# A change to a kernel

A Trainium2 kernel in raw Bass. Each change is traced through the code before it is run; then its result is given, and at the end why.

## The inputs

From the reference program:

~~~python
D_MODEL = 1024
BATCH = 1
SEQ = 1024
DEPTH = 1
DEC_BATCH = 1
DEC_SEQ = 32
PAST_LEN = 512
CHUNK = 64
EPS = 1e-6
NEG_INF = -1e30
Q_BLOCK = 128
A_HEADS = 8
A_DK = 64
A_DV = 2 * A_DK
S_INNER = 2 * D_MODEL
S_HEAD_P = 64
S_HEADS = S_INNER // S_HEAD_P
S_GROUPS = 4
S_HPG = S_HEADS // S_GROUPS
S_STATE = 128
S_CONV = 4
S_CONV_DIM = S_INNER + 2 * S_GROUPS * S_STATE
P_HEADS = 8
P_NKEYS = 128
P_EXPERTS = P_NKEYS * P_NKEYS
P_DKEY = 128
P_TOPK = 16
P_BLOCK = 256
PLE_DIM = 256
C_Q = A_HEADS * 2 * A_DK
C_K = A_HEADS * 2 * A_DK
C_V = A_HEADS * A_DV
C_Z = S_INNER
C_XBC = S_CONV_DIM
C_DT = S_HEADS
C_GATE = 2 * D_MODEL
IN_COLS = C_Q + C_K + C_V + C_Z + C_XBC + C_DT + C_GATE
SPLIT_AT = (C_Q, C_Q + C_K, C_Q + C_K + C_V, C_Q + C_K + C_V + C_Z,
            C_Q + C_K + C_V + C_Z + C_XBC, C_Q + C_K + C_V + C_Z + C_XBC + C_DT)
kernel_name = 'hybrid_diffattn_ssd_peer_stream_step'
~~~

The reference program's inputs, by name, type and shape:

~~~text
x_prompt: float32 [1, 1024, 1024]
x_sample: float32 [1, 32, 1024]
p_prompt: float32 [1, 1, 1024, 256]
p_sample: float32 [1, 1, 32, 256]
cache_k: float32 [1, 1, 512, 8, 2, 64]
cache_v: float32 [1, 1, 512, 8, 128]
state_conv: float32 [1, 1, 3, 3072]
state_ssm: float32 [1, 1, 32, 64, 128]
norm_mix_g: float32 [1, 1024]
w_in: float32 [1, 1024, 10272]
lam_q1: float32 [1, 64]
lam_k1: float32 [1, 64]
lam_q2: float32 [1, 64]
lam_k2: float32 [1, 64]
attn_subln_g: float32 [1, 128]
w_attn_o: float32 [1, 1024, 1024]
conv_w: float32 [1, 4, 3072]
conv_b: float32 [1, 3072]
dt_bias: float32 [1, 32]
a_log: float32 [1, 32]
d_skip: float32 [1, 32]
ssm_norm_g: float32 [1, 2048]
w_ssm_o: float32 [1, 2048, 1024]
w_out: float32 [1, 1024, 1024]
norm_ffn_g: float32 [1, 1024]
peer_wq: float32 [1, 1024, 1024]
peer_k1: float32 [1, 128, 64]
peer_k2: float32 [1, 128, 64]
peer_u: float32 [1, 16384, 1024]
peer_v: float32 [1, 16384, 1024]
norm_ple_g: float32 [1, 1024]
ple_w_gate: float32 [1, 1024, 1024]
ple_w_proj: float32 [1, 256, 1024]
final_norm_g: float32 [1024]
~~~

## The kernel

This version passes the check below. Parts that the changes do not touch are left out, as marked.

~~~python
from contextlib import ExitStack
import numpy as np
import concourse.bass as bass
from concourse import mybir
F32 = mybir.dt.float32
F32R = mybir.dt.float32r
U32 = mybir.dt.uint32
I32 = mybir.dt.int32
ALU = mybir.AluOpType
ACT = mybir.ActivationFunctionType
AX_X = mybir.AxisListType.X
P = 128
D = 1024
DK = D // P
SEQ, DEC, PAST = 1024, 32, 512
T = SEQ + DEC
NPT = SEQ // P
NT = NPT + 1
# ... lines 19 to 21 left out
H = 8
AK = 64
CH = 64
SIN = 2048
SH, SP_, SG, SN = 32, 64, 4, 128
SCONV, SCD = 4, 3072
PH, PNK, PTOP = 8, 128, 16
PSLOT = PH * PTOP
PLE = 256
C_Q, C_K, C_V, C_Z, C_XBC, C_DT, C_G = 0, 1024, 2048, 3072, 5120, 8192, 8224
IN_COLS = 10272
PANEL = 512
# ... lines 34 to 39 stand in the diff
def hold(engine, gate, sem, value):
    engine.wait_ge(sem, value)
    engine.sem_inc(gate, 1)
class Stage:
# ... lines 44 to 53 left out
    def sb(self, name, shape, dt=F32):
        return self.stack.enter_context(self.nc.sbuf_tensor(f"{self.tag}_{name}", shape, dt))
    def ps(self, name, shape, dt=F32):
        return self.stack.enter_context(self.nc.psum_tensor(f"{self.tag}_{name}", shape, dt))
    def sem(self, name):
        self.semaphores.append(self.nc.alloc_semaphore(name=f"{self.tag}_{name}"))
        return self.semaphores[-1]
    def sems(self, name, n):
        return [self.sem(f"{name}{i}") for i in range(n)]
# ... lines 63 to 67 left out
    last = len(left) - 1
# ... lines 69 to 90 left out
def project_convolve_scan(nc, io, dr, c):
    NB, NBS, NST = 6, 5, 4
# ... lines 93 to 99 left out
    PANELS = ([("qk", 0, C_Q, PANEL)] + [("xbc", i * PANEL, C_XBC, PANEL) for i in range(6)]
# ... lines 101 to 104 left out
    FIRST = [sum(UNITS[:p]) + (p > 0) for p in range(len(PANELS) + 1)]
# ... lines 106 to 124 left out
        before = min(max(n - FIRST[XFIRST], 0), 6 * UNITS[XFIRST])
# ... lines 126 to 134 left out
        first, last = RUNS[b]
# ... lines 136 to 144 left out
    with Stage(nc, "proj") as s:
# ... lines 146 to 149 left out
        part, fold = s.sb("part", [P, PANEL]), s.sb("fold", [P, SH])
# ... lines 151 to 156 left out
        bias, alog, skip = s.sb("bias", [P, SH]), s.sb("alog", [P, SH]), s.sb("skip", [P, SH])
        yss, yms, yrr = (s.sb(n, [P, 2]) for n in ("yss", "yms", "yrr"))
        shared, at = s.sb("shared", [P, (NT + 1) * D]), [0]
# ... lines 160 to 162 left out
        def blocks(x, n):
            return x.rearrange("p (k n) -> p k n", n=n)
        xt = blocks(piece(shared, NT * D), D)
        hc = [blocks(piece(shared, 4 * P), P) for i in range(2)]
        at[0] = 0
# ... lines 168 to 170 left out
        rows = [blocks(piece(shared, NT * P), P) for b in range(2)]
        at[0] = 0
# ... lines 173 to 181 left out
        at[0] = 0
# ... lines 183 to 190 left out
        at[0] = 0
        A, L, M = [piece(lead0, GH * P) for b in range(2)], piece(lead0, GH * P), piece(lead0, GH * P)
        at[0] = 0
# ... lines 194 to 198 left out
        bank = [s.ps(f"bank{i}", [P, PANEL])[:] for i in range(NBS)]
# ... lines 200 to 219 left out
        mm_done, evac_done, stored = s.sem("mm_done"), s.sem("evac_done"), s.sems("stored", NST)
# ... lines 221 to 234 left out
        def w_cols(base, n=PANEL):
            return io["w_in"][0].rearrange("(k p) n -> p k n", p=P)[:, :, base:base + n]
        with nc.Block() as block:
# ... lines 238 to 797 left out
            def _(pe):
# ... lines 799 to 946 left out
                for p in range(1, len(PANELS)):
                    pe.wait_ge(w_split, 2 * p + 2)
                    for i, (n, a, b) in enumerate(units(p)):
# ... lines 950 to 975 left out
                        if p == XLAST + 1 and i == 4:
                            pe.wait_ge(tail_kept, 2 * BLOCKS)
# ... lines 978 to 986 stand in the diff
    def groups(n):
        blocks = [(k, P) for k in range(n + 1)] if n < SAMPLE else [(k, P) for k in range(KC)] + [(KC, DEC)]
# ... lines 989 to 999 left out
    with Stage(nc, "attn") as s:
# ... lines 1001 to 1013 left out
        iot = s.sb("iot", [P, SEQ], I32)
        lv = s.sb("lv", [P, 4, AK])
# ... lines 1016 to 1022 stand in the diff
        ob = [s.ps(f"ob{p}", [P, 512]) for p in range(2)]
        dist_i, dist_done = s.sem("dist_i"), s.sem("dist_done")
        lam_in, lam_step, lam_exp = s.sem("lam_in"), s.sem("lam_step"), s.sem("lam_exp")
        head_in, values_in, head_used = s.sems("head_in", 2), s.sems("values_in", 2), s.sems("head_used", 2)
        scored, biased, ntop_done, exp_done = s.sems("scored", 2), s.sems("biased", 2), s.sem("ntop_done"), s.sems("exp_done", 2)
        inv_done, scaled, w_done, slope_done = s.sem("inv_done"), s.sem("scaled"), s.sem("w_done"), s.sem("slope_done")
        turned, turn_out, o_done, o_out, gate = s.sems("turned", 2), s.sems("turn_out", 2), s.sem("o_done"), s.sem("o_out"), s.sem("gate")
# ... lines 1030 to 1043 left out
        with nc.Block() as block:
# ... lines 1045 to 1058 left out
            def _(sp):
                for n, name in enumerate(("lam_q1", "lam_k1", "lam_q2", "lam_k2")):
                    sp.dma_start(lv[:, n, :], io[name].broadcast_to([P, AK])).then_inc(lam_in, 16)
                for b in range(2):
                    sp.sem_inc(stored[b], 64)
                def store(i, b, col):
                    sp.wait_ge(o_out, step_of(i, NTILES * b + NTILES - 1, 3))
# ... lines 1066 to 1072 stand in the diff
                        store(i, b, i * (2 * P) + b * P)
                load_ahead(sp)
# ... lines 1075 to 1195 left out
            def _(pe):
# ... lines 1197 to 1212 left out
                def scores(i, m):
                    b, n = m // NTILES, tile_of(m)
                    for j in range(2):
                        hold(pe, pe_gate, biased[j], step_of(i, m))
                        half = slice(AK * j, AK * j + AK)
                        if n < SAMPLE:
                            W = (n + 1) * P
# ... lines 1220 to 1256 left out
                with pe.Fori(0, H // 2) as i:
                    keys_turned(i, 0)
                    scores(i, 0)
                    for m in range(STEPS + 2):
# ... lines 1261 to 1264 left out
                        if m >= 2:
# ... lines 1266 to 1275 stand in the diff
    SLOTS = 8
    ITS = PSLOT // SLOTS
    HALF = 512
    TILE_ITS = [ITS if t < NPT else ITS * DEC // P for t in range(NT)]
    FIRST = [sum(TILE_ITS[:t]) for t in range(NT + 1)]
    TOTAL = FIRST[NT]
    PAIRS, SEGS = PH // 2, 5
# ... lines 1283 to 1285 left out
    TK, TK_IND, TK_NEG = 29, 13, 23
    LAST = NT - 1
    HEAD_AT = ((2, 0), (2, 4), (3, 0), (3, 4), (4, 0), (4, 4), (5, 0), (5, 4))
    CB, WR = D // P, 3
    NG = len(GROUPS)
    SIZE = [len(g) for g in GROUPS]
    OFF = [sum(SIZE[:g]) for g in range(NG + 1)]
    W = 3 * P + DEC
# ... lines 1294 to 1304 stand in the diff
                if s < 2 and m < 2 * SIZE[g]:
                    units.append(("turn", g, s + 1, m, time + STEP[g] - 1, 1))
# ... lines 1307 to 1325 stand in the diff
    def h2_stores(g):
        return 16 * (OFF[g + 1] - KEPT)
    def mixed(g):
        return ends("out", g, 3, CB - 1)
# ... lines 1330 to 1334 left out
        return sum(rows_of(t) for t in GROUPS[g])
# ... lines 1336 to 1339 left out
    def part_unit(n):
        g, at = divmod(n, 4 * CB)
        return ("part" if at < 3 * CB else "out", g, at // CB, at % CB)
    def gated_part(n):
        return n // (2 * CB), 1 + n // CB % 2, n % CB
    def part_number(g, p, m):
        return (g * 4 + p) * CB + m
    def row_number(g, p, i):
# ... lines 1348 to 1357 stand in the diff
    def due(tile, n):
        if tile == 0:
            return (n - SEGS) // 3 if n >= SEGS else -1
        if tile == LAST:
            return FIRST[tile - 1] + 6 + n * 4 // 9
        if LATE[tile]:
            return FIRST[tile - 1] + 6 + LATE[tile] + n * 3 // SEGS
        return FIRST[tile - 1] + 6 + n * 4 // SEGS
    def segments_at(g):
        return [(tile, n // SEGS, n % SEGS) for tile in range(NT) for n in range(PAIRS * SEGS) if due(tile, n) == g]
    WHOLE = LAST * PSLOT
# ... lines 1369 to 1382 left out
    with Stage(nc, "peer") as s:
        space, taken = s.sb("space", [P, 16960]), [0]
        gall, gsub, keys = s.sb("gall", [P, 3 * CB]), s.sb("gsub", [P, 1]), s.sb("keys", [P, P])
        uv = [s.sb(f"uv{q}", [P, 2 * D]) for q in range(4)]
        def part_of_space(n):
            taken[0] += n
            return space[:, taken[0] - n:taken[0]]
        def blocks(x, n):
            return x.rearrange("p (k n) -> p k n", n=n)
# ... lines 1392 to 1394 left out
        sm = blocks(part_of_space(CB * W), W)
        gt = [part_of_space(W) for b in range(2)]
# ... lines 1397 to 1402 stand in the diff
        hTf = blocks(part_of_space(DK * P), P)
        keys_in, gain_in, att_stored = s.sem("keys_in"), s.sem("gain_in"), s.sems("att_stored", 2)
        w_in, gt_in, row_in = s.sems("w_in", WR), s.sems("gt_in", 2), s.sems("row_in", 2)
# ... lines 1406 to 1418 left out
        def load_ahead(sp):
# ... lines 1420 to 1423 left out
            sp.dma_start(gall[:, CB:3 * CB], io["ssm_norm_g"].rearrange("a (k p) -> p (a k)", p=P), allow_slow_non_contiguous=True).then_inc(gain_in, 16)
            sp.dma_start(gsub[:], io["attn_subln_g"].rearrange("a p -> p a"), allow_slow_non_contiguous=True).then_inc(gain_in, 16)
            for n in range(WR):
# ... lines 1427 to 1434 stand in the diff
        keysT = s.sb("keysT", [P, P])
# ... lines 1436 to 1453 left out
        best, pos = s.sb("best", [P, 2, PTOP]), s.sb("pos", [P, 2, PTOP], U32)
# ... lines 1455 to 1460 stand in the diff
        sb_ = [s.ps(f"sb{q}", [P, 4, P]) for q in range(2)]
# ... lines 1462 to 1481 left out
        o_squared, o_meaned, o_rooted, o_normed = (s.sem(n) for n in ("o_squared", "o_meaned", "o_rooted", "o_normed"))
# ... lines 1483 to 1489 stand in the diff
            else:
                eng.wait_ge(h2_in, 16 * (t - KEPT + 1))
        def source(t):
            return x2f if t < FIN_LATE else x2
        with nc.Block() as block:
            @block.sync
            def _(sp):
# ... lines 1497 to 1532 left out
                def load_weights(n):
# ... lines 1534 to 1540 stand in the diff
                    r, before = rows_of(GROUPS[g][i]), row_of(q - 2)
                    if (g, PART_OF[p], i) == (0, 0, 0):
                        for b in range(2):
                            sp.wait_ge(att_stored[b], 64 * (H // 2 + 1))
                    sp.wait_ge(unit_made, unit_at["turn", before[0], before[1], 2 * before[2] + 1] + 1)
                    sp.dma_start(row[q % 2][0:r, :], row_from(q)).then_inc(row_in[q % 2], 16)
                def load_x(g):
                    sp.wait_ge(unit_made, unit_at["part", g, 2, 0])
                    for i, t in enumerate(GROUPS[g]):
                        r = rows_of(t)
# ... lines 1551 to 1557 stand in the diff
                def store_h2(g, i):
                    t = GROUPS[g][i]
                    r = rows_of(t)
                    sp.wait_ge(h2_done, OFF[g] + i + 1)
                    sp.dma_start(dr["h2"][tokens(t, r), :], x1m[0:r, i, :]).then_inc(h2_stored, 16)
                def load_last_weights():
                    sp.wait_ge(h2_stored, h2_stores(NG - 1))
# ... lines 1565 to 1580 stand in the diff
                            load_x(g)
# ... lines 1582 to 1586 left out
                def finishing(time):
                    if time == FIN_LOAD:
# ... lines 1589 to 1595 stand in the diff
                        if time == base - 2:
# ... lines 1597 to 1627 left out
            def _(pool):
                pool.iota(seq[:], [[1, PTOP]], base=0, channel_multiplier=0).then_inc(seq_done, 1)
                def fetch(t, g, it, k):
                    n, col = g * SLOTS + k, it * SLOTS + k
                    if n >= SLOTS:
                        pool.wait_ge(v_done, handled(n - SLOTS))
# ... lines 1634 to 1639 stand in the diff
                                n, r = OFF[g] + i, rows_of(t)
                                pool.wait_ge(o_meaned, n + 1)
                                pool.tensor_tensor(orr[0:r, :], oms[0:r, :], c.neghalf[0:r, 0:H], ALU.pow).then_inc(o_rooted, 1)
# ... lines 1643 to 1661 left out
            def _(dve):
# ... lines 1663 to 1823 left out
                def out_out(n, g, m):
# ... lines 1825 to 1832 left out
                    x.then_inc(unit_out, 1)
# ... lines 1834 to 1840 stand in the diff
                    dve.tensor_tensor_reduce(scratch, x1m[0:r, i, :], x1m[0:r, i, :], 1.0, 0.0, ALU.mult, ALU.add,
# ... lines 1842 to 1846 left out
                def norm_ffn(g, i):
# ... lines 1848 to 1850 left out
                    if not kept:
# ... lines 1852 to 1860 stand in the diff
                        elif kind == "out" and start + length == time:
# ... lines 1862 to 1886 left out
                def finish(t, part):
                    r, a, d = rows_of(t), t * FIN_ACT, t * FIN_DVE
                    if part == "mean":
                        dve.wait_ge(fin_act, a + 1)
                        mean(t)
                    elif part == "root":
                        dve.wait_ge(fin_act, a + 2)
                        root(t, d + 1)
                    elif part == "out":
                        dve.wait_ge(fin_act, a + 8)
                        if t == LAST - 1:
                            dve.wait_ge(late_embed, 1)
                            dve.tensor_tensor(y[:, 0:HALF], y[:, 0:HALF], emb7[0], ALU.mult).then_inc(half_out, 1)
                            dve.tensor_tensor(y[:, HALF:D], y[:, HALF:D], emb7[1], ALU.mult).then_inc(fin_dve, 1)
                            dve.wait_ge(half_out, 1)
                        else:
                            dve.wait_ge(fin_pe, t * FIN_PE + 6)
                            dve.tensor_tensor(y[0:r, :], y[0:r, :], fo[0:r, :], ALU.mult).then_inc(fin_dve, 1)
                        dve.wait_ge(fin_dve, d + 7)
                        dve.tensor_tensor(y[0:r, :], y[0:r, :], source(t)[0:r, :], ALU.add).then_inc(fin_dve, 1)
                    elif part == "mean of out":
                        dve.wait_ge(fin_act, a + 9)
                        mean(t)
                    else:
                        dve.wait_ge(fin_act, a + 10)
                        root(t, d + 9)
                        dve.wait_ge(fin_dve, d + 14)
                        dve.wait_ge(gfin_in, 16)
                        dve.scalar_tensor_tensor(out=y[0:r, :], in0=y[0:r, :], scalar=fr[0:r, 0:1], in1=gfin[0:r, :],
                                                 op0=ALU.mult, op1=ALU.mult).then_inc(fin_dve, 1)
# ... lines 1917 to 1953 left out
                def finish_piece(t, it):
                    if t == LAST and it == 1:
                        finish(t - 1, "root")
                    for n in range(FIN_LATE):
                        step = FIRST[t] + it - (FIN_BASE + FIN_EVERY * n)
                        if step == 1:
# ... lines 1960 to 1970 stand in the diff
                for part in range(SEGS):
# ... lines 1972 to 1975 left out
                for t in range(NT):
                    for it in range(TILE_ITS[t]):
# ... lines 1978 to 1983 left out
                            choose_next(tile, p, part)
# ... lines 1985 to 1995 stand in the diff
                            mixing(g * SLOTS + k)
# ... lines 1997 to 2009 left out
            def _(act):
# ... lines 2011 to 2101 left out
                def finish(t, part):
                    r, d, p = rows_of(t), t * FIN_DVE, t * FIN_PE
                    if part == "square":
                        if t < FIN_LATE:
                            act.wait_ge(x2f_in, 16 * (t + 1))
                        else:
                            act.wait_ge(acc_out, t + 1)
                        if t:
                            act.wait_ge(fin_dve, (t - 1) * FIN_DVE)
                            act.wait_ge(fin_pe, (t - 1) * FIN_PE + 3)
                            act.wait_ge(fin_act, t * FIN_ACT)
                        else:
                            act.wait_ge(h2_stored, h2_stores(NG - 1))
                        act.activation(h3[0:r, :], source(t)[0:r, :], ACT.Square, accum_out=fss[t % 2][0:r, :]).then_inc(fin_act, 1)
                    elif part == "root":
                        act.wait_ge(fin_dve, d + 1)
                        act.activation(ft[0:r, :], fss[t % 2][0:r, :], ACT.Sqrt).then_inc(fin_act, 1)
                    elif part == "embedding":
                        act.wait_ge(fin_pe, p + 1)
                        act.activation(plT[:, :, 0:r], blocks(bank[0], P)[:, 0:PLE // P, 0:r], ACT.Copy).then_inc(fin_act, 1)
                    elif part == "norm":
                        act.wait_ge(fin_dve, d + 6)
                        act.activation(h3[0:r, :], source(t)[0:r, :], ACT.Copy, scale=fr[0:r, 0:1]).then_inc(fin_act, 1)
                    elif part == "rows":
                        for j in range(2):
                            act.wait_ge(fin_pe, p + (j + 2))
                            act.activation(hTf[:, 4 * j:4 * j + 4, 0:r], blocks(bank[j], P)[:, :, 0:r], ACT.Copy).then_inc(fin_act, 1)
                    elif part == "gate":
                        if t:
                            act.wait_ge(y_stored, t * 16)
                        for j in range(2):
                            act.wait_ge(fin_pe, p + (j + 4))
                            act.activation(y[0:r, j * HALF:(j + 1) * HALF], fo[0:r, j * HALF:(j + 1) * HALF], ACT.Sigmoid).then_inc(fin_act, 1)
                    elif part == "square of out":
                        act.wait_ge(fin_dve, d + 8)
                        act.activation(h3[0:r, :], y[0:r, :], ACT.Square, accum_out=fss[t % 2][0:r, :]).then_inc(fin_act, 1)
# ... lines 2138 to 2143 stand in the diff
                    if it == 1:
# ... lines 2145 to 2153 left out
                def finish_piece(t, it):
                    for n in range(FIN_LATE):
# ... lines 2156 to 2158 left out
                        elif step == 1:
                            finish(n, "root")
# ... lines 2161 to 2173 stand in the diff
                            finish(t - 1, "root")
# ... lines 2175 to 2197 left out
                for t in range(NT):
                    r = rows_of(t)
                    for it in range(TILE_ITS[t]):
                        g = FIRST[t] + it
                        for k in range(SLOTS):
# ... lines 2203 to 2208 stand in the diff
                                finish(t - 1, "square")
# ... lines 2210 to 2223 left out
            def _(pe):
# ... lines 2225 to 2349 left out
                def finish_piece(t, it, k):
                    for n in range(FIN_LATE):
                        step = FIRST[t] + it - (FIN_BASE + FIN_EVERY * n)
                        if (step, k) == (1, 4):
# ... lines 2354 to 2362 stand in the diff
                            finish(t - 1, "embedding")
# ... lines 2364 to 2373 left out
                def turn_row(n, g, p, at):
# ... lines 2375 to 2377 left out
                        pe.wait_ge(o_normed, OFF[g] + i + 1)
# ... lines 2379 to 2385 stand in the diff
                    x.then_inc(unit_made, 1)
                def branch(n, g, p, m, first, last):
# ... lines 2388 to 2394 stand in the diff
                        x.then_inc(unit_made, 1)
                def project(n, g, m, first, last):
# ... lines 2397 to 2403 stand in the diff
                        x = pe.matmul(bank[n % 2][0:r, i * P:(i + 1) * P], sm[:, k, inside(i, r)], w[q % WR][:, k, :],
# ... lines 2405 to 2415 stand in the diff
                            else:
# ... lines 2417 to 2475 left out
        def sb(stack, name, shape, dt=F32):
            return stack.enter_context(nc.sbuf_tensor(name, shape, dt))
        self.ident = sb(whole, "ident", [P, P])
# ... lines 2479 to 2523 left out
    arrays, io = {}, {}
# ... lines 2525 to 2530 left out
        io[name] = nc.dram_tensor(f"in_{name}_dram", a.shape, _mybir.dt.from_np(a.dtype), kind="ExternalInput").ap()
# ... lines 2532 to 2534 left out
    for i, (name, shape, _) in enumerate(_OUTS):
        io[name] = nc.dram_tensor(f"out_{i}_dram", shape, F32, kind="ExternalOutput").ap()
    io["cache_k2"] = io["cache_k"].rearrange("a b t h j d -> (a b t) (h j d)")
    io["cache_v2"] = io["cache_v"].rearrange("a b t h d -> (a b t) (h d)")
    dr = {name: nc.dram_tensor(f"scratch_{name}", shape, F32, kind="Internal").ap() for name, shape in SCRATCH.items()}
# ... lines 2540 to 2542 left out
    return tuple(_np.asarray(g).reshape(shape) for g, (_, _, shape) in zip(got, _OUTS))
~~~

## The check

Each version is built for the chip and then run in the instruction-level simulator with its race detector on. The run must end, and the outputs must be finite and agree with the reference within bounds. A version can fail by a data race, a semaphore race, a deadlock, NaN or inf, wrong values, a read of memory that it has not written, or a refusal by the build. The simulator fills memory that was never written with NaN and refuses most reads of bytes that still belong to an earlier tile. The race detector takes semaphore waits and drains, with what follows from them, as order. Queue order serves between TensorE's matmuls and transposes, except in the row-tile case below; on another engine it does not order a compute instruction's write after an earlier compute instruction's read, whatever the distance. It also counts as data races, when nothing orders them, two engines on one PSUM bank and 32-partition quadrant, reads included; two matmuls from different row tiles of one tiling mode into one bank and quadrant; and two Pool instructions in which different Q7 cores both read or both write the same 16 partitions, the cores being counted from each operand's start partition. A wait on an engine's compute instruction covers its earlier compute instructions. Most reads of SBUF or PSUM bytes last written under another tensor's name are refused, padding included.

## Change 1, to the kernel above

~~~diff
--- before.py
+++ after.py
@@ -34,6 +34,7 @@
 NSPLIT = 3
 TS = T // NSPLIT
 GROUPS = ((0, 1), (2, 3, 4), (5, 6, 7, NPT))
+EARLY, DEFERRED = (0, 1, 2, 3, 4), (5, 6, 7)
 NEG = -1e30
 def rows_of(t):
     return P if t < NPT else DEC
@@ -978,9 +979,9 @@
                             pe.wait_ge(rows_out, 3 * RBLOCKS)
                             for q in range(2):
                                 pe.transpose(tb[q][0:PRE * BLOCKS, 0, :], tailr[:, q, :, :].rearrange("p r c -> p (r c)"), c.ident[:]).then_inc(tail_turned, 1)
-def differential_attention(nc, io, dr, c, negdist, krow, orow, stored, load_ahead):
+def differential_attention(nc, io, dr, c, negdist, neglam, krow, orow, stored, load_ahead):
     SAMPLE = NPT
-    ORDER = (0, 7, 1, 6, 2, 5, 3, 4, SAMPLE)
+    ORDER = EARLY + (SAMPLE,)
     NTILES = len(ORDER)
     STEPS = 2 * NTILES
     KC = PAST // P
@@ -1016,7 +1017,6 @@
         lp = s.sb("lp", [P, 2, AK])
         ld = s.sb("ld", [P, 2])
         le = s.sb("le", [P, 2])
-        neglam = s.sb("neglam", [P, 1])
         ratio = [s.sb(f"ratio{p}", [P, 1]) for p in range(2)]
         S = [s.ps(f"S{j}", [P, SEQ]) for j in range(2)]
         tp = [s.ps(f"tp{p}", [P, 4, P]) for p in range(2)]
@@ -1066,7 +1066,8 @@
                     cols = bass.ds(col, P)
                     sp.dma_start(io["k_prompt_out"].rearrange("(t p) c -> p t c", p=P)[:, :, cols], krow[b][:, 0:NPT, :]).then_inc(stored[b], 16)
                     sp.dma_start(io["k_sample_out"][:, cols], krow[b][0:DEC, NPT, :]).then_inc(stored[b], 16)
-                    sp.dma_start(dr["att"][0:SEQ, :].rearrange("(t p) c -> p t c", p=P)[:, :, cols], orow[b][:, 0:NPT, :]).then_inc(stored[b], 16)
+                    rows = dr["att"][0:len(EARLY) * P, :].rearrange("(t p) c -> p t c", p=P)
+                    sp.dma_start(rows[:, :, cols], orow[b][:, 0:len(EARLY), :]).then_inc(stored[b], 16)
                     sp.dma_start(dr["att"][SEQ:T, cols], orow[b][0:DEC, NPT, :]).then_inc(stored[b], 16)
                 with sp.Fori(0, H // 2 - 1) as i:
                     for b in range(2):
@@ -1266,10 +1267,10 @@
                             product(i, m - 2)
                         if 1 <= m <= STEPS:
                             weights_turned(i, m - 1)
-def attend(nc, io, dr, c, krow, orow, stored, load_ahead):
+def attend(nc, io, dr, c, neglam, krow, orow, stored, load_ahead):
     with Stage(nc, "bias") as s:
         negdist = s.sb("negdist", [P, SEQ])
-        differential_attention(nc, io, dr, c, negdist, krow, orow, stored, load_ahead)
+        differential_attention(nc, io, dr, c, negdist, neglam, krow, orow, stored, load_ahead)
 def tokens(t, r):
     return slice(t * P, t * P + r)
 def retrieve_and_finish(nc, io, dr, c):
@@ -1294,11 +1295,30 @@
     ROWS = [(g, s, i) for g in range(NG) for s in range(3) for i in range(SIZE[g])]
     PE_AHEAD, POOL_BEHIND = 3, 6
     PART_OF = (1, 2, 0)
-    STEP, GAP, HEAD = (6, 5, 8), 6, 20
-    LATE = [4 if t == GROUPS[1][0] else 0 for t in range(NT)]
+    STEP, GAP, HEAD = (6, 5, 5), 6, 20
+    LATE = [{GROUPS[1][0]: 4, GROUPS[2][0]: 6}.get(t, 0) for t in range(NT)]
+    ND = len(DEFERRED)
+    DSTEPS, DSLOTS, DHEAD, DTAIL = H * ND, 7, 22, 4
     units = [("turn", 0, 0, at, at, 1) for at in range(2 * SIZE[0])]
     time = 2 * SIZE[0] + 2
     for g in range(NG):
+        if g == NG - 1:
+            time += DHEAD - GAP + PE_AHEAD
+            D0 = time
+            for s in range(DSTEPS + 2):
+                if s >= 2:
+                    units.append(("values", s - 2, 0, 0, time, 1))
+                if s < DSTEPS:
+                    units += [("score", s, n // 2, n % 2, time + 1 + n, 1) for n in range(4)]
+                if 1 <= s <= DSTEPS:
+                    units += [("wturn", s - 1, n, 0, time + 5 + n, 1) for n in range(2)]
+                time += DSLOTS
+            D1 = time - DSLOTS + DTAIL
+            time += 1
+            for at in range(2 * SIZE[g]):
+                units.append(("turn", g, 0, at, time, 1))
+                time += 2
+            time += 2
         for s in range(3):
             for m in range(CB):
                 units.append(("part", g, s, m, time, STEP[g] - 1))
@@ -1307,19 +1327,35 @@
                 time += STEP[g]
         for m in range(CB):
             units.append(("out", g, 3, m, time, STEP[g] - 1))
-            if g + 1 < NG and m < 2 * SIZE[g + 1]:
+            if g + 1 < NG - 1 and m < 2 * SIZE[g + 1]:
                 units.append(("turn", g + 1, 0, m, time + STEP[g] - 1, 1))
             time += STEP[g]
         time += GAP
         if g == 0:
             LEAD = time + HEAD
     units = [u[:4] + (u[4] - LEAD, u[5]) for u in units]
+    D0, D1 = D0 - LEAD - PE_AHEAD, D1 - LEAD - PE_AHEAD
     unit_at = {u[:4]: n for n, u in enumerate(units)}
     def starts(kind, g, p, m):
         return units[unit_at[kind, g, p, m]][4]
     def ends(kind, g, p, m):
         u = units[unit_at[kind, g, p, m]]
         return u[4] + u[5]
+    BY_ACT = ("wturn", "values")
+    def outs(n):
+        return sum(u[0] not in BY_ACT for u in units[:n + 1])
+    def acts(n):
+        return sum(u[0] in BY_ACT for u in units[:n + 1])
+    def deferred_tile(s):
+        return DEFERRED[s % ND]
+    def deferred_width(s):
+        return (deferred_tile(s) + 1) * P
+    def exps_at(s):
+        return D0 + DSLOTS * s + 6
+    def combine_at(s):
+        return D0 + DSLOTS * s + 9
+    def load_time(n, before, g):
+        return max(before, D1) if g == NG - 1 else before
     def group_of(t):
         return next(g for g in range(NG) if t in GROUPS[g])
     KEPT = 1
@@ -1348,10 +1384,11 @@
         return ROWS.index((g, p, i))
     def row_of(q):
         return ROWS[q]
-    FIN_BASE, FIN_EVERY, FIN_LATE = 60, 9, LAST - 1
-    FIN_LOAD = SLOTS * (FIN_BASE - 5)
+    FIN_BASE, FIN_EVERY, FIN_LATE = 76, 7, LAST - 1
+    FIN_LOAD, FIN_SCALE = SLOTS * (FIN_BASE - 5), FIN_BASE - 1
     assert mixed(NG - 1) + 14 < FIN_LOAD
     assert mixed(1) + 9 + SIZE[1] < PSLOT + SLOTS * LATE[GROUPS[1][0]]
+    assert mixed(2) + 9 + SIZE[2] < FIRST[GROUPS[2][0] - 1] * SLOTS + SLOTS * LATE[GROUPS[2][0]]
     T0 = mixed(0)
     assert T0 + GAP + HEAD < 0
     assert FIN_BASE + FIN_EVERY * (FIN_LATE - 1) > FIRST[FIN_LATE]
@@ -1397,6 +1434,14 @@
         gffn = part_of_space(D)
         x1m = blocks(space[:, CB * W:CB * W + max(SIZE) * D], D)
         taken[0] = 0
+        dk, dq = [part_of_space(SEQ) for b in range(2)], [part_of_space(ND * P) for b in range(2)]
+        dv = [blocks(part_of_space(SEQ), P) for b in range(2)]
+        de = [[part_of_space(SEQ) for b in range(2)] for j in range(2)]
+        dw = [part_of_space(SEQ) for b in range(2)]
+        dwT = [blocks(part_of_space(SEQ), P) for b in range(2)]
+        ddist, drow = part_of_space(SEQ), [part_of_space(P) for b in range(2)]
+        assert taken[0] <= 16960 - D
+        taken[0] = 0
         wg, we = blocks(part_of_space(DK * D), D), blocks(part_of_space(PLE // P * D), D)
         gfin, h3, y, x2f = (part_of_space(D) for n in range(4))
         pl, plT = part_of_space(PLE), blocks(part_of_space(PLE), P)
@@ -1427,8 +1472,9 @@
                 sp.dma_start(w[n], weights_from(n)).then_inc(w_in[n], 16)
             for n in range(2):
                 sp.dma_start(gt[n][:, 0:width(0)], gates_from(n)).then_inc(gt_in[n], 16)
+        neglam = s.sb("neglam", [P, 1])
         krow, orow = ([blocks(uv[2 * n + b][:, 0:NT * P], P) for b in range(2)] for n in range(2))
-        attend(nc, io, dr, c, krow, orow, att_stored, load_ahead)
+        attend(nc, io, dr, c, neglam, krow, orow, att_stored, load_ahead)
         wq, gple = s.sb("wq", [P, DK, D]), s.sb("gple", [P, DK])
         oss, oms, orr = (s.sb(n, [P, H]) for n in ("oss", "oms", "orr"))
         xss, xms, xrr = (s.sb(n, [P, max(SIZE)]) for n in ("xss", "xms", "xrr"))
@@ -1455,6 +1501,8 @@
         ab, abf = s.sb("ab", [P, 2, 2, PTOP], U32), s.sb("abf", [P, 2, 2, PTOP])
         sel = s.sb("sel", [P, 2, 2, PTOP])
         negbest, ex, tot, rtot = s.sb("negbest", [P, 2]), s.sb("ex", [P, 2, PTOP]), s.sb("tot", [P, 2]), s.sb("rtot", [P, 2])
+        dtop, dntop, dtot, dinv, dratio = ([s.sb(f"{n}{b}", [P, w]) for b in range(2)]
+                                           for n, w in (("dtop", 4), ("dntop", 2), ("dtot", 2), ("dinv", 2), ("dratio", 1)))
         fss, fr, ft = [s.sb(f"fss{b}", [P, 1]) for b in range(2)], s.sb("fr", [P, 1]), s.sb("ft", [P, 1])
         acc = s.ps("acc", [P, D])
         tb = [s.ps(f"tb{q}", [P, 4, P]) for q in range(2)]
@@ -1483,7 +1531,14 @@
         unit_made, unit_out, gated = s.sem("unit_made"), s.sem("unit_out"), s.sem("gated")
         x_squared, x_meaned, x_rooted, h2_done, x1_stored, h2_stored = (
             s.sem(n) for n in ("x_squared", "x_meaned", "x_rooted", "h2_done", "x1_stored", "h2_stored"))
+        d_in, d_dist, d_slope, d_top = s.sems("d_in", 2), s.sem("d_dist"), s.sem("d_slope"), s.sem("d_top")
+        d_exp, d_ratio, d_w, d_stored, unit_act = s.sem("d_exp"), s.sem("d_ratio"), s.sem("d_w"), s.sems("d_stored", 2), s.sem("unit_act")
         bank = [fo[:, HALF * b:HALF * (b + 1)] for b in range(2)]
+        def emptied(eng, n):
+            if units[n][0] in BY_ACT:
+                eng.wait_ge(unit_act, acts(n))
+            else:
+                eng.wait_ge(unit_out, outs(n))
         def h2_ready(eng, t):
             if t < KEPT:
                 eng.wait_ge(h2_done, t + 1)
@@ -1534,7 +1589,7 @@
                     sp.wait_ge(unit_made, unit_at[part_unit(n - WR)] + 1)
                     sp.dma_start(w[n % WR], weights_from(n)).then_inc(w_in[n % WR], 16)
                 def load_gates(n):
-                    sp.wait_ge(unit_out, unit_at[("part",) + gated_part(n - 2)] + 1)
+                    sp.wait_ge(unit_out, outs(unit_at[("part",) + gated_part(n - 2)]))
                     sp.dma_start(gt[n % 2][:, 0:width(gated_part(n)[0])], gates_from(n)).then_inc(gt_in[n % 2], 16)
                 def load_row(q):
                     g, p, i = row_of(q)
@@ -1551,7 +1606,7 @@
                         x = io["x_sample"][0] if r == DEC else io["x_prompt"][0, tokens(t, r), :]
                         sp.dma_start(x1m[0:r, i, :], x).then_inc(x_in, 16)
                 def store_x1(g):
-                    sp.wait_ge(unit_out, unit_at["out", g, 3, CB - 1] + 1)
+                    sp.wait_ge(unit_out, outs(unit_at["out", g, 3, CB - 1]))
                     for i, t in enumerate(GROUPS[g]):
                         r = rows_of(t)
                         sp.dma_start(dr["x1"][tokens(t, r), :], x1m[0:r, i, :]).then_inc(x1_stored, 16)
@@ -1565,16 +1620,41 @@
                     sp.dma_start(wg[:], io["ple_w_gate"][0].rearrange("(k p) n -> p k n", p=P)).then_inc(wg_in, 16)
                     sp.dma_start(we[:], io["ple_w_proj"][0].rearrange("(k p) n -> p k n", p=P)).then_inc(we_in, 16)
                     sp.dma_start(gfin[:], io["final_norm_g"].rearrange("(a d) -> a d", a=1).broadcast_to([P, D])).then_inc(gfin_in, 16)
+                def load_deferred_head(h):
+                    b = h % 2
+                    if h < 2:
+                        sp.wait_ge(h2_stored, h2_stores(1))
+                    else:
+                        sp.wait_ge(unit_made, unit_at["values", ND * (h - 2) + ND - 1, 0, 0] + 1)
+                    cols = slice(h * P, (h + 1) * P)
+                    sp.dma_start(dk[b], dr["chan"][C_K + h * P:C_K + (h + 1) * P, 0:SEQ]).then_inc(d_in[b], 16)
+                    sp.dma_start(dq[b], dr["chan"][cols, DEFERRED[0] * P:SEQ]).then_inc(d_in[b], 16)
+                    sp.dma_start(dv[b], io["v_prompt_out"].rearrange("(t p) c -> p t c", p=P)[:, :, cols]).then_inc(d_in[b], 16)
+                def store_deferred(s):
+                    cols = slice(s // ND * P, (s // ND + 1) * P)
+                    sp.wait_ge(unit_act, acts(unit_at["values", s, 0, 0]))
+                    sp.dma_start(dr["att"][tokens(deferred_tile(s), P), cols], drow[s % 2]).then_inc(d_stored[s % 2], 16)
+                def deferred(time):
+                    for h in range(H):
+                        if time == (D0 - 8 + h if h < 2 else D0 + DSLOTS * (ND * (h - 2) + ND + 1) + 1):
+                            load_deferred_head(h)
+                    for s in range(DSTEPS):
+                        if time == D0 + DSLOTS * (s + 2) + 2:
+                            store_deferred(s)
+                    if time == D1:
+                        for b in range(2):
+                            sp.wait_ge(d_stored[b], 16 * DSTEPS // 2)
                 def mixing(time):
+                    deferred(time)
                     for n in range(WR, NG * 4 * CB):
-                        if ends(*part_unit(n - WR)) == time:
+                        if load_time(n, ends(*part_unit(n - WR)), part_unit(n)[1]) == time:
                             load_weights(n)
                     for n in range(2, NG * 2 * CB):
-                        if ends("part", *gated_part(n - 2)) + 1 == time:
+                        if load_time(n, ends("part", *gated_part(n - 2)) + 1, gated_part(n)[0]) == time:
                             load_gates(n)
                     for q in range(2, len(ROWS)):
                         g, p, i = row_of(q - 2)
-                        if ends("turn", g, p, 2 * i + 1) == time:
+                        if load_time(q, ends("turn", g, p, 2 * i + 1), row_of(q)[0]) == time:
                             load_row(q)
                     for g in range(NG):
                         if starts("part", g, 2, 0) + 1 == time:
@@ -1589,7 +1669,7 @@
                         load_last_weights()
                     for t in range(FIN_LATE):
                         base = SLOTS * (FIN_BASE + FIN_EVERY * t)
-                        if time == base + SLOTS * 10 + 7:
+                        if time == base + SLOTS * 7 + 7:
                             store_y(t)
                     for t in range(FIN_LATE):
                         base = SLOTS * (FIN_BASE + FIN_EVERY * t)
@@ -1634,6 +1714,9 @@
                     pool.indirect_dma_start(uv[k][:], None, io["peer_uv"], bass.IndirectOffsetOnAxis(
                         ap=idx[t % 2][:, col:col + 1], axis=0)).then_inc(uv_in[k], 16)
                 def mixing(time):
+                    if time == D0 - 4:
+                        pool.wait_ge(h2_stored, h2_stores(1))
+                        pool.iota(ddist.bitcast(I32), [[-1, SEQ]], base=SEQ - P, channel_multiplier=1).then_inc(d_dist, 1)
                     for g in range(NG):
                         for i, t in enumerate(GROUPS[g]):
                             if starts("turn", g, 2, 2 * i) - 3 == time:
@@ -1834,7 +1917,7 @@
                 def x_square(g, i):
                     n, r = OFF[g] + i, rows_of(GROUPS[g][i])
                     if i == 0:
-                        dve.wait_ge(unit_out, unit_at["out", g, 3, CB - 1] + 1)
+                        dve.wait_ge(unit_out, outs(unit_at["out", g, 3, CB - 1]))
                     else:
                         dve.wait_ge(x_squared, n)
                     scratch = sm[0:r, 0:3, :].rearrange("p k n -> p (k n)")[:, 0:D]
@@ -1852,9 +1935,60 @@
                         dve.wait_ge(x1_stored, 16 * OFF[g + 1])
                     dve.scalar_tensor_tensor(out=h2[:] if kept else x1m[0:r, i, :], in0=x1m[0:r, i, :], scalar=xrr[0:r, i:i + 1], in1=gffn[0:r, :],
                                              op0=ALU.mult, op1=ALU.mult).then_inc(h2_done, 1)
+                def distances(part):
+                    if part == 0:
+                        dve.wait_ge(d_dist, 1)
+                        dve.tensor_copy(ddist, ddist.bitcast(I32)).then_inc(d_dist, 1)
+                    elif part == 1:
+                        dve.wait_ge(d_dist, 2)
+                        dve.tensor_scalar(ddist, ddist, 4.0, None, ALU.mult).then_inc(d_dist, 1)
+                    else:
+                        dve.wait_ge(d_dist, 3)
+                        dve.scalar_tensor_tensor(out=ddist, in0=ddist, scalar=-1.0, in1=ddist, op0=ALU.mult, op1=ALU.min).then_inc(d_dist, 1)
+                        dve.wait_ge(d_dist, 4)
+                        dve.memset(ddist[0:CH, SEQ - CH:SEQ], NEG).then_inc(d_slope, 1)
+                def score_out(n, s, j, half):
+                    b, h, first = s % 2, s // ND, half * HALF
+                    last = min(first + HALF, deferred_width(s))
+                    off = SEQ - deferred_width(s)
+                    dve.wait_ge(unit_made, n + 1)
+                    if j == 0 and half == 0:
+                        dve.wait_ge(d_slope, h + 1)
+                        if s >= 2:
+                            dve.wait_ge(d_w, s - 1)
+                    dve.tensor_tensor_reduce(de[j][b][:, first:last], bank[n % 2][:, 0:last - first], ddist[:, off + first:off + last], 1.0, -3.0e38,
+                                             ALU.add, ALU.max, dtop[b][:, 2 * j + half:2 * j + half + 1]).then_inc(unit_out, 1)
+                    if j == 1 and half == 1:
+                        dve.wait_ge(unit_out, outs(n))
+                        for i in range(2):
+                            dve.tensor_scalar(dntop[b][:, i:i + 1], dtop[b][:, 2 * i:2 * i + 1], dtop[b][:, 2 * i + 1:2 * i + 2], -AK ** -0.5,
+                                              ALU.max, ALU.mult).then_inc(d_top, 1)
+                        if s % ND == ND - 1:
+                            dve.tensor_scalar(ddist, ddist, 0.5, None, ALU.mult).then_inc(d_slope, 1)
+                def combine_deferred(s):
+                    b, e = s % 2, deferred_width(s)
+                    dve.wait_ge(d_exp, 2 * (s + 1))
+                    if s >= 2:
+                        dve.wait_ge(unit_act, acts(unit_at["values", s - 2, 0, 0]))
+                    dve.reciprocal(dinv[b][:], dtot[b][:]).then_inc(d_ratio, 1)
+                    dve.wait_ge(d_ratio, 2 * s + 1)
+                    dve.tensor_scalar(dratio[b][:], dinv[b][:, 1:2], dtot[b][:, 0:1], neglam[:, 0:1], ALU.mult, ALU.mult).then_inc(d_ratio, 1)
+                    dve.wait_ge(d_ratio, 2 * s + 2)
+                    dve.scalar_tensor_tensor(out=dw[b][:, 0:e], in0=de[1][b][:, 0:e], scalar=dratio[b][:, 0:1], in1=de[0][b][:, 0:e],
+                                             op0=ALU.mult, op1=ALU.add).then_inc(d_w, 1)
+                def deferred(time):
+                    for part in range(3):
+                        if time == D0 - 2 + part:
+                            distances(part)
+                    for s in range(DSTEPS):
+                        if time == combine_at(s):
+                            combine_deferred(s)
                 def mixing(time):
+                    deferred(time)
                     for n, (kind, g, p, m, start, length) in enumerate(units):
-                        if kind == "turn" and start + 2 == time:
+                        if kind == "score" and start - PE_AHEAD + 1 == time:
+                            score_out(n, g, p, m)
+                        if kind == "turn" and start + (1 - PE_AHEAD if (g, p) == (NG - 1, 0) else 2) == time:
                             turned_out(n, g, p, m)
                         elif kind == "part" and start + length == time:
                             part_out(n, g, p, m)
@@ -1960,11 +2094,11 @@
                             finish(n, "mean")
                         elif step == 2:
                             finish(n, "root")
-                        elif step == 8:
+                        elif step == 5:
                             finish(n, "out")
-                        elif step == 9:
+                        elif step == 6:
                             finish(n, "mean of out")
-                        elif step == 10:
+                        elif step == 7:
                             finish(n, "scale")
                 for time in range(-LEAD, T0 + GAP + 1):
                     mixing(time)
@@ -1985,11 +2119,11 @@
                         finish_piece(t, it)
                         if t == LAST - 1 and it == ITS - 1:
                             weigh(LAST, PAIRS - 1)
-                        if FIN_BASE < g <= FIN_BASE + DK // 2:
-                            if g == FIN_BASE + 1:
+                        if FIN_SCALE <= g < FIN_SCALE + DK // 2:
+                            if g == FIN_SCALE:
                                 dve.wait_ge(wg_in, 16)
                                 dve.wait_ge(gple_in, 16)
-                            for k in range(2 * (g - FIN_BASE - 1), 2 * (g - FIN_BASE)):
+                            for k in range(2 * (g - FIN_SCALE), 2 * (g - FIN_SCALE) + 2):
                                 dve.tensor_scalar(wg[:, k, :], wg[:, k, :], gple[:, k:k + 1], None, ALU.mult).then_inc(wg_scaled, 1)
                         for k in range(4, SLOTS):
                             slot(g * SLOTS + k)
@@ -2138,6 +2272,30 @@
                     else:
                         act.wait_ge(fin_dve, d + 9)
                         act.activation(ft[0:r, :], fss[t % 2][0:r, :], ACT.Sqrt).then_inc(fin_act, 1)
+                def exps_deferred(s):
+                    b, e = s % 2, deferred_width(s)
+                    act.wait_ge(d_top, 2 * (s + 1))
+                    for j in range(2):
+                        act.activation(de[j][b][:, 0:e], de[j][b][:, 0:e], ACT.Exp, bias=dntop[b][:, j:j + 1], scale=AK ** -0.5,
+                                       accum_out=dtot[b][:, j:j + 1]).then_inc(d_exp, 1)
+                def weights_turned_out(n, s, half):
+                    first, last = 4 * half, min(4 * half + 4, deferred_tile(s) + 1)
+                    act.wait_ge(unit_made, n + 1)
+                    act.activation(dwT[s % 2][:, first:last, :], blocks(bank[n % 2], P)[:, 0:last - first, :], ACT.Copy).then_inc(unit_act, 1)
+                def values_out(n, s):
+                    act.wait_ge(unit_made, n + 1)
+                    if s >= 2:
+                        act.wait_ge(d_stored[s % 2], 16 * (s // 2))
+                    act.activation(drow[s % 2], bank[n % 2][:, 0:P], ACT.Copy, scale=dinv[s % 2][:, 0:1]).then_inc(unit_act, 1)
+                def deferred(time):
+                    for s in range(DSTEPS):
+                        if time == exps_at(s):
+                            exps_deferred(s)
+                    for n, (kind, s, half, _, start, _) in enumerate(units):
+                        if kind == "wturn" and start - PE_AHEAD == time:
+                            weights_turned_out(n, s, half)
+                        elif kind == "values" and start - PE_AHEAD + 1 == time:
+                            values_out(n, s)
                 def prepare_piece(t, it):
                     n = t + 1
                     it -= LATE[n]
@@ -2161,13 +2319,13 @@
                         elif step == 2:
                             finish(n, "embedding")
                             finish(n, "norm")
+                        elif step == 3:
+                            finish(n, "rows")
                         elif step == 4:
-                            finish(n, "rows")
+                            finish(n, "gate")
+                        elif step == 5:
+                            finish(n, "square of out")
                         elif step == 6:
-                            finish(n, "gate")
-                        elif step == 8:
-                            finish(n, "square of out")
-                        elif step == 9:
                             finish(n, "root of out")
                     if t == LAST:
                         if it == 0:
@@ -2203,6 +2361,7 @@
                             if t and it == 0 and k == 1:
                                 sum_out(t - 1)
                             weights(t, g, it, k)
+                            deferred(g * SLOTS + k)
                             if t < LAST and it == ITS - 1 and SLOTS - k <= groups_of(t + 1):
                                 rep_copy(t + 1, PAIR - (SLOTS - k) if t + 1 < LAST else 0)
                             if t == LAST and it == 0 and k == 1:
@@ -2354,9 +2513,9 @@
                             finish(n, "embedding")
                         elif (step, k) == (3, 3):
                             finish(n, "turn")
-                        elif step == 5 and k % 2:
+                        elif step == 4 and k % 2 == 0:
                             finish(n, "gate", k // 4, k // 2 % 2)
-                        elif (step, k) == (7, 1):
+                        elif (step, k) == (5, 1):
                             finish(n, "embed")
                     if t == LAST:
                         if (it, k) == (0, 2):
@@ -2379,7 +2538,7 @@
                     else:
                         pe.wait_ge(row_in[q % 2], 16 * (q // 2 + 1))
                     if n >= 2:
-                        pe.wait_ge(unit_out, n - 1)
+                        emptied(pe, n - 2)
                     for k in range(4):
                         col = (4 * j + k) * P
                         x = pe.transpose(bank[n % 2][:, k * P:k * P + r], row[q % 2][0:r, col:col + P], c.ident[0:r, 0:r])
@@ -2388,7 +2547,7 @@
                     q, e = part_number(g, p, m), width(g)
                     if first == 0:
                         pe.wait_ge(w_in[q % WR], 16 * (q // WR + 1))
-                        pe.wait_ge(unit_out, max(n - 1, unit_at["turn", g, p, 2 * SIZE[g] - 1] + 1))
+                        emptied(pe, max(n - 2, unit_at["turn", g, p, 2 * SIZE[g] - 1]))
                     for k in range(first, last):
                         x = pe.matmul(bank[n % 2][:, 0:e], w[q % WR][:, k, :], xb[p % 2][:, k, 0:e], start=(k == 0), stop=(k == CB - 1))
                     if last == CB:
@@ -2397,7 +2556,7 @@
                     q = part_number(g, 3, m)
                     if first == 0:
                         pe.wait_ge(w_in[q % WR], 16 * (q // WR + 1))
-                        pe.wait_ge(unit_out, max(n - 1, unit_at["part", g, 2, CB - 1] + 1))
+                        emptied(pe, max(n - 2, unit_at["part", g, 2, CB - 1]))
                     for at in range(first, last):
                         i, k = at // CB, at % CB
                         r = rows_of(GROUPS[g][i])
@@ -2405,11 +2564,40 @@
                                       start=(k == 0), stop=(k == CB - 1))
                     if last == SIZE[g] * CB:
                         x.then_inc(unit_made, 1)
+                def score(n, s, j, half):
+                    b, i = s // ND % 2, s % ND
+                    first, last = half * HALF, min((half + 1) * HALF, deferred_width(s))
+                    side = slice(AK * j, AK * (j + 1))
+                    if i == 0 and j == 0 and half == 0:
+                        pe.wait_ge(d_in[b], 48 * (s // ND // 2 + 1))
+                    emptied(pe, n - 2)
+                    pe.matmul(bank[n % 2][:, 0:last - first], dq[b][side, i * P:(i + 1) * P], dk[b][side, first:last],
+                              start=True, stop=True).then_inc(unit_made, 1)
+                def turn_weights(n, s, half):
+                    first, last = 4 * half, min(4 * half + 4, deferred_tile(s) + 1)
+                    pe.wait_ge(d_w, s + 1)
+                    emptied(pe, n - 2)
+                    for k in range(first, last):
+                        x = pe.transpose(bank[n % 2][:, (k - first) * P:(k - first + 1) * P], dw[s % 2][:, k * P:(k + 1) * P], c.ident[:])
+                    x.then_inc(unit_made, 1)
+                def weigh_values(n, s):
+                    b, last = s // ND % 2, deferred_tile(s)
+                    emptied(pe, unit_at["wturn", s, 1, 0])
+                    emptied(pe, n - 2)
+                    for k in range(last + 1):
+                        x = pe.matmul(bank[n % 2][:, 0:P], dwT[s % 2][:, k, :], dv[b][:, k, :], start=(k == 0), stop=(k == last))
+                    x.then_inc(unit_made, 1)
                 def mixing(time):
                     for n, (kind, g, p, m, start, length) in enumerate(units):
                         if start <= time < start + length:
                             at = time - start
-                            if kind == "turn":
+                            if kind == "score":
+                                score(n, g, p, m)
+                            elif kind == "wturn":
+                                turn_weights(n, g, p)
+                            elif kind == "values":
+                                weigh_values(n, g)
+                            elif kind == "turn":
                                 turn_row(n, g, p, m)
                             elif kind == "part":
                                 branch(n, g, p, m, CB * at // length, CB * (at + 1) // length)
~~~

### Trace

1. The diff in order.
   - `EARLY`, `DEFERRED` split the prompt tiles. Attention uses `ORDER = EARLY + (SAMPLE,)`, so NTILES goes 9→6 and STEPS 18→12. `neglam` moves to the peer stage, and the att store narrows to five tiles.
   - The unit timetable gains score/wturn/values units before group 2. STEP[2] goes 8→5, `LATE` gains tile 5 with 6, and `outs`/`acts` and the D0/D1 times appear.
   - FIN_BASE goes 60→76 and FIN_EVERY 9→7, with the steps of the late finish compressed.
   - `space` gets a deferred overlay (dk, dq, dv, de, dw, dwT, ddist, drow). Small SBUF tiles and semaphores d_* and unit_act are added.
   - SP gains loads and stores, and Pool an iota. DVE gains distances, score_out and combine; ACT gains exps and copies; PE gains three unit kinds.

2. Timetable by hand. Group 0 ends at raw 198, so time is 204 and LEAD 224. Group 1 takes 32·5=160, ending at 364, then 370 after GAP. `time += DHEAD - GAP + PE_AHEAD` gives 389. The 26 steps of 7 end at 571, eight turns run from 572, parts from 590, and the last out starts at 745.
   - Shifted, D0=162, D1=341 and mixed(2)=525.
   - The asserts: 525+14 < 568; 139+12 < 160; 525+13 < 512+48; 76+42 > 112; T0=-27 and -1 < 0. All hold.

3. Does the overlay destroy live data? sm 3328 (W=416), gt 832, three w of 1024 and gffn 1024 are in `space`, with row and xb on partly unseen lines. The deferred pieces sum to 2048+768+2048+4096+2048+2048+1024+256 = 14336 elements, under the asserted 15936. SP's first load and Pool's iota both wait `h2_stored, h2_stores(1)`, which follows all group 1 work. The DVE and ACT writers and PE's reads chain from these through d_dist, d_slope, d_in and unit_made. At D1, SP waits `d_stored[b], 16 * DSTEPS // 2` (192 each) before group 2 loads, and `load_time` keeps those loads at or after D1. The last store_deferred is at 162+177=339, before 341. This closes.

4. PSUM banks. Score uses partitions 0-63 for j=0 and 64-127 for j=1, hence different row tiles. Can two meet in one bank? Unit n uses `bank[n % 2]`, and `emptied(pe, n - 2)` waits for DVE or ACT to have evacuated that bank. The values unit's n-2 is wturn half 0 and n-1 is half 1; both waits are on unit_act. The first g2 turn has n-2 = wturn(23,1), on unit_act. No pair is open.

5. Buffers over steps s. At s=2, score_out waits d_w ≥ 1, so combine(0) has read de[·][0]. combine(2) waits for values(0) on unit_act, freeing dinv and dw. values(2) waits d_stored[0] ≥ 16, freeing drow. At s=23 the same waits give d_w ≥ 22 and d_stored[1] ≥ 176. Halving ddist waits `unit_out, outs(n)`, covering earlier readers. The next head waits d_slope ≥ h+1.

6. Values of the deferred part. ddist = 896 - c + p. With off = 1024 - width this is query minus key; times 4, then min(-x, x), gives -4|x|. With scale 1/8 that is slope 0.5, halved per head. The 64×64 corner masked with NEG is the chunk rule. dratio = neglam·tot0/tot1, and the final scale is 1/tot0. The arithmetic is consistent. Operands are legal: one PSUM input, fp32 pointer scalars.

7. Late finish. ACT "rows" moves to step 3, while PE's turn is `(step, k) == (3, 3)`. "gate" moves to step 4, while PE's gate runs at step 4, k=0,2,4,6. ACT now waits within the same step for PE. This is safe only if ACT calls finish_piece after it has issued the weights PE needs up to k=6. That call is on left-out lines, so the question stays open.

8. `LATE[5] = 6` enters `due`: `FIRST[tile - 1] + 6 + LATE[tile] + n * 3 // SEGS`, for n = 0..19 (PAIRS 4, SEGS 5). Where does each tile's list end?
   - Ordinary tile: last is 6 + 76//5 = 21, that is FIRST[tile]+5. The next tile begins at FIRST[tile]+6, with no overlap.
   - Tile 2, LATE 4: 6+4+57//5 = 21. Again +5, exactly before the next tile.
   - Tile 5, LATE 6: n=17 gives 12+10=22, n=18 gives 22, n=19 gives 12+11=23. So FIRST[5]+6, +6, +7.
   - Tile 6, LATE 0: n=0 and n=1 at FIRST[5]+6, n=2 at +7.
   
   With FIRST[5]=80, `segments_at(86)` yields (5,3,2), (5,3,3), (6,0,0), (6,0,1). `segments_at(87)` yields (5,3,4), (6,0,2). Tile 6's first pair therefore begins on DVE before the last segment of tile 5's last pair.

9. Does that matter? The chain keeps one copy of `best`, `pos`, `ab`, `sel`, `negbest`, `ex`, `tot`, `rtot`. Its constants `TK, TK_IND, TK_NEG = 29, 13, 23` read as 29 counts per pair on a running counter. The body of choose_next is left out. The Trainium skill says of VectorE that its per-op drain does not make a same-engine read-after-write safe, so a dependent chain needs a wait or an explicit drain. If pair (6,0) waits on base 24·29 plus an offset, the counts of (5,3,4) are missing. They are issued only after those waits in DVE's own stream, so DVE would wait for its own later increments. No printed line reorders or guards the segments.

10. Other places. Early pairs stay in time: tile 5 pair 0 ends at offset 14 < 16, and pair 3 at 23 < 28. FIN_SCALE scales wg in its 75..78, before the gate at 80. SP's h≥2 load is at D0+21h-13, before the first score at D0+21h+1. d_in counts to 48 per head, and a buffer's next load follows a PE completion.

11. Weighing. The deferred arithmetic, overlay and bank order close. The riskiest finding is the overlap of tiles 5 and 6 in `due`, which breaks a serial counted chain on DVE. Its likely form is a wait that DVE's own later instruction must satisfy. The same-step ACT/PE waits of the late finish, if they fail, fail the same way. A stall is the forecast; wrong values or a data race come second if the unseen waits are looser.

Verdict before the run: it deadlocks (chance of passing: 27 in 100).

### Result

The version deadlocked.

~~~text
DeadlockException: Deadlock detected!
simulate(): machine quiescent with 18 timeline(s) still parked — deadlock:
  core 0 I-12871: parked on SemWait { wait: SyncWait { sync_type: semaphore, id: 138, ant_name: Some("peer_fin_dve"), wait_mode: sem_ge_imm, wait_value: Some(23), wait_reg: None }, receive_overhead_ns: 0 }
  core 0 I-15818: parked on SemWait { wait: SyncWait { sync_type: semaphore, id: 151, ant_name: Some("peer_v_done"), wait_mode: sem_ge_imm, wait_value: Some(349), wait_reg: None }, receive_overhead_ns: 8 }
  core 0 I-22201: parked on SemWait { wait: SyncWait { sync_type: semaphore, id: 139, ant_name: Some("peer_tk"), wait_mode: sem_ge_imm, wait_value: Some(700), wait_reg: None }, receive_overhead_ns: 7 }
[cut]
~~~

## Trying a fix

Steps 8 and 9 found it. The wait for `peer_tk` at 700 is 24·29 + 4, inside pair (6,0), while (5,3,4) is still unissued. `LATE` of 6 causes this; a repair must end tile 5 by FIRST[5]+5, and 4 also keeps the `mixed(2)` assert.

~~~diff
--- before.py
+++ after.py
@@ -1297,5 +1297,5 @@
     PART_OF = (1, 2, 0)
     STEP, GAP, HEAD = (6, 5, 5), 6, 20
-    LATE = [{GROUPS[1][0]: 4, GROUPS[2][0]: 6}.get(t, 0) for t in range(NT)]
+    LATE = [{GROUPS[1][0]: 4, GROUPS[2][0]: 4}.get(t, 0) for t in range(NT)]
     ND = len(DEFERRED)
     DSTEPS, DSLOTS, DHEAD, DTAIL = H * ND, 7, 22, 4
~~~

Tile 5's last segment moves to 6 + 4 + 11 = 21, the turn FIRST[5]+5, before tile 6 begins at +6, as tile 2 already does. The new assert still holds, 538 < 544. The risk is the thinner margin for the group 2 h2 rows on left-out lines, or a later fault in the compressed finish. Chance of passing: 69 in 100.

The patched version passed the check.

The run confirms that `LATE` 4 keeps the count order, though not on a chip. The patch cures the fault; it gives up two turns of tile 5's delay, and the margin is 538 against 544. "must end tile 5 by FIRST[5]+5" is too strict: `segments_at` lists tile 5 before tile 6 within one turn, so +6 keeps the order. Placing 700 inside (6,0) rested on left-out choose_next. `due` still lacks an assert on this.

## Why change 1 failed

The deciding rule comes from the code and the message: a chain counted on one running counter has to be issued in count order, because a wait cannot be met by an increment that stands behind it on the same engine. Before the change only tile 2 was late. Its list ended one turn before tile 3's began, so the counts came in order. A chip would hang too, since by the Trainium skill VectorE's queue is strict FIFO; that was not run.

The trace in hindsight. Steps 8 and 9 decided it. Step 9 inferred the base wait from `TK`, because the body of choose_next is left out; the message supports it. Step 7 left the same-step ACT and PE waits open on left-out call order; the patched version keeps those lines, so they do not deadlock in the simulator. Step 10's limit of 28 for pair 3 also rests on left-out lines.

To carry over. When a work list is shifted by a per-tile delay, compute the last entry of the delayed tile against the first entry of the next one, if both share a running counter issued on one in-order engine.
